# A change to a kernel

A Trainium2 kernel in Tile. Each change is traced through the code before it is run; then its result is given, and at the end why.

## The inputs

From the reference program:

~~~python
D_MODEL = 2048
BATCH = 1
SEQ = 256
DEPTH = 2
N_MIXERS = 2
N_CONV_LAYERS = (DEPTH + N_MIXERS - 1) // N_MIXERS
N_ATTN_LAYERS = DEPTH // N_MIXERS
CONV_WIDTH = 31
DIFF_HEADS = 8
DIFF_HEAD_DIM = D_MODEL // (2 * DIFF_HEADS)
DIFF_V_DIM = 2 * DIFF_HEAD_DIM
D_FF = 4 * D_MODEL
ROPE_THETA = 10000.0
Q_BLOCK = 128
DEEPNORM_ALPHA = (2.0 * DEPTH) ** 0.25
DEEPNORM_BETA = (8.0 * DEPTH) ** -0.25
LN_EPS = 1e-5
RMS_EPS = 1e-5
LAMBDA_PARAM_STD = 0.1
MAX_POS_OFFSET = 1024
kernel_name = "hybrid_conformer_conv_diff_attn_deepnorm_adaln"
~~~

The reference program's inputs, by name, type and shape:

~~~text
x: float32 [1, 256, 2048]
c: float32 [1, 2048]
positions: int32 [1, 256]
ada_w: float32 [2, 2048, 12288]
ada_b: float32 [2, 12288]
ln_mix_g: float32 [2, 2048]
ln_mix_b: float32 [2, 2048]
ln_ffn_g: float32 [2, 2048]
ln_ffn_b: float32 [2, 2048]
conv_pw1_w: float32 [1, 2048, 4096]
conv_pw1_b: float32 [1, 4096]
conv_dw_w: float32 [1, 31, 2048]
conv_dw_b: float32 [1, 2048]
conv_ln_g: float32 [1, 2048]
conv_ln_b: float32 [1, 2048]
conv_pw2_w: float32 [1, 2048, 2048]
conv_pw2_b: float32 [1, 2048]
attn_qkv_w: float32 [1, 2048, 6144]
attn_lq1: float32 [1, 128]
attn_lk1: float32 [1, 128]
attn_lq2: float32 [1, 128]
attn_lk2: float32 [1, 128]
attn_subln_g: float32 [1, 256]
attn_o_w: float32 [1, 2048, 2048]
mlp_w1: float32 [2, 2048, 8192]
mlp_b1: float32 [2, 8192]
mlp_w2: float32 [2, 8192, 2048]
mlp_b2: float32 [2, 2048]
~~~

## The kernel

This version passes the check below. Parts that the changes do not touch are left out, as marked.

~~~python
import math
from contextlib import ExitStack
import numpy as np
import concourse.bass as bass
import concourse.tile as tile
from concourse import mybir
from concourse._compat import with_exitstack
from concourse.masks import make_identity
F32 = mybir.dt.float32
F32R = mybir.dt.float32r
I32 = mybir.dt.int32
AF = mybir.ActivationFunctionType
# ... lines 13 to 15 left out
P = 128
D = 2048
S = 256
NT = S // P
KC = D // P
DFF = 4 * D
NG = 512
CW = 31
# ... lines 24 to 35 stand in the diff
AHEAD = 4
POOL_LO = (3,)
U_WAIT = 2
# ... lines 39 to 44 left out
GF_USE = (2,0,1,1)
ACT_B = (0, 2)
ACT_Q = (0,2)
# ... lines 48 to 61 stand in the diff
RMS_EPS = 1e-5
LAMBDA_INIT = 0.8 - 0.6 * math.exp(-0.3 * 1)
NEG = -1e30
SH_M, SC_M, G_M, SH_F, SC_F, G_F = range(6)
# ... lines 66 to 72 left out
def trunk(
    ctx: ExitStack,
    tc: tile.TileContext,
    x, c, positions, ada_w, ada_b, ln_mix_g, ln_mix_b, ln_ffn_g, ln_ffn_b,
    conv_pw1_w, conv_pw1_b, conv_dw_w, conv_dw_b, conv_ln_g, conv_ln_b,
    conv_pw2_w, conv_pw2_b, attn_qkv_w, attn_lq1, attn_lk1, attn_lq2, attn_lk2,
    attn_subln_g, attn_o_w, mlp_w1, mlp_b1, mlp_w2, mlp_b2, inv_freq, out,
):
    nc = tc.nc
    const = ctx.enter_context(tc.tile_pool(name="const", bufs=1))
    big = ctx.enter_context(tc.tile_pool(name="big", bufs=1))
    wraw = ctx.enter_context(tc.tile_pool(name="wraw", bufs=N_RAW))
    wsp = ctx.enter_context(tc.tile_pool(name="wsp", bufs=N_SP))
    work = ctx.enter_context(tc.tile_pool(name="work", bufs=2))
    small = ctx.enter_context(tc.tile_pool(name="small", bufs=2))
    dram = ctx.enter_context(tc.tile_pool(name="dram", bufs=2, space=bass.MemoryType.DRAM))
    early = ExitStack()
    araw = early.enter_context(tc.tile_pool(name="araw", bufs=2))
    econv = early.enter_context(tc.tile_pool(name="econv", bufs=1))
# ... lines 92 to 95 left out
    def tp_tile(name):
        return ps_tp[0].tile([P, 512], F32, tag="tp", name=name)
    def mm_bank(name):
        return ps_mm.tile([P, NG], F32, tag="mm", name=name)
    ident = const.tile([P, P], F32, name="ident")
    make_identity(nc, ident)
    ones = const.tile([P, P], F32, name="ones")
# ... lines 103 to 106 left out
        nc.gpsimd.tensor_tensor(dst, src, neg_half.broadcast_to([P, n]), op=ALU.pow)
    def load_rows(rows_list, name, queue=None):
        rt = work.tile([P, P], F32, tag="S", name=f"rows_{name}", bufs=3)
        o = 0
        for r in rows_list:
            (queue or nc.scalar).dma_start(rt[o:o + r.shape[0], :], r)
            o += r.shape[0]
        return rt[:o, :]
    def as_cols(rt, name):
        n = rt.shape[0]
        pt = tp_tile(f"pt_{name}")
# ... lines 118 to 123 left out
    c_rows = load_rows([vec_rows(c[0])], "c", nc.sync)
    adab0_rows = load_rows([vec_rows(ada_b[0])], "adab0")
    vtok = big.tile([P, NT, D], F32, tag="uTl", name="vtok")
# ... lines 127 to 139 stand in the diff
    nc.vector.tensor_tensor(cond, cond, cT, op=ALU.mult)
    condr = const.tile([P, KC, 32], F32, tag="early1", name="condr")
    nc.vector.tensor_copy(condr, cond.unsqueeze(2).broadcast_to([P, KC, 32]))
    z = big.tile([P, NT, D], F32, name="z")
    ticks, put_off, trailing = [0], [], []
    def defer(n, fn):
        put_off.append((ticks[0] + n, fn))
    def tick(n=1):
        ticks[0] += n
        due = [f for d, f in put_off if d <= ticks[0]]
        put_off[:] = [(d, f) for d, f in put_off if d > ticks[0]]
        for f in due:
            f()
        flush()
    def flush():
        while trailing:
            trailing.pop(0)()
    adab = []
# ... lines 158 to 190 stand in the diff
                nc.tensor.matmul(pt[:, f:f + 1], lhsT=st["acc"][:, f * P:(f + 1) * P], rhs=ones[:, 0:1],
                                 start=True, stop=True)
            nc.vector.tensor_tensor(m[:, f0:f0 + nf], pt[:, :nf], adab[i][:, v * KC + f0:v * KC + f0 + nf],
                                    op=ALU.add)
            if f0 + nf == KC:
                mods[(i, v)] = m
        def row(kc):
            wv = st[kc // per]
            if kc == 0 and w > NG:
                pool, tag = ((econv, "acc0") if f0 == 0 else (work, "bc_gb"))
                st["acc"] = pool.tile([P, 2 * NG], F32, tag=tag, name=f"aacc_{i}_{v}_{f0}", bufs=1)
            elif kc == 0:
                st["acc"] = work.tile([P, NG], F32, tag="C", name=f"aacc_{i}_{v}_{f0}")[:, :w]
            if kc == 0:
                nc.vector.tensor_scalar(st["acc"], wv[:, 0, :], cond[:, 0:1], None, ALU.mult)
            else:
                nc.vector.scalar_tensor_tensor(st["acc"], wv[:, kc % per, :], cond[:, kc:kc + 1],
                                               st["acc"], ALU.mult, ALU.add)
        def step(a):
            if a not in st:
                st[a] = load(a)
            for kc in range(a * per, (a + 1) * per):
                row(kc)
            if kc == KC - 1:
                defer(DVE_WAIT, finish)
        loads = [lambda a=a: st.update({a: load(a)}) for a in range(KC // per)]
        if first:
            return loads, [[lambda kc=kc: row(kc) for kc in range(a * per, (a + 1) * per)]
                           for a in range(KC // per)], finish
# ... lines 220 to 226 stand in the diff
                nc.tensor.transpose(out=pt[:, f * P:(f + 1) * P], in_=st["rows"][:, f * P:(f + 1) * P],
                                    identity=ident)
            mf = m[:, f0:f0 + nf]
            nc.vector.tensor_reduce(mf, pt[:, :w].rearrange("p (f r) -> p f r", f=nf)[:, :, 0::32], axis=AX.X,
                                    op=ALU.add)
            nc.vector.tensor_tensor(mf, mf, adab[i][:, v * KC + f0:v * KC + f0 + nf], op=ALU.add)
            if f0 + nf == KC:
                mods[(i, v)] = m
        def step(a):
            wv = st.pop(a, None)
            if wv is None:
                wv = load(a)
            if a == 0:
                st["ps"] = ps_ada.tile([P, NG], F32, tag="ada", name=f"aps_{i}_{v}_{f0}")[:, :w]
            for kc in range(a * per, (a + 1) * per):
                r = 32 * (kc % 4)
                nc.tensor.matmul(st["ps"][r:r + 32, :], lhsT=condr[:, kc, :], rhs=wv[:, kc % per, :],
                                 start=(kc < 4), stop=(kc >= KC - 4))
            if kc == KC - 1:
                st["rows"] = work.tile([P, NG], F32, tag="A", name=f"arow_{i}_{v}_{f0}")[:, :w]
                nc.scalar.copy(st["rows"], st["ps"])
                if not first:
                    defer(2, finish)
        steps = [lambda a=a: step(a) for a in range(KC // per)]
        if first:
            return [lambda a=a: st.update({a: load(a)}) for a in range(KC // per)], steps, finish
        if apart:
            return [lambda a=a: st.update({a: load(a)}) for a in range(KC // per)], steps
        return steps
    def ada_steps(i, v, q0=0, m=None):
        st = {}
        c0, nr = q0 * NG, 32 * (4 - q0)
        def step(kc):
            w = wraw.tile([P, 2048], F32, tag="raw", name=f"adaw_{i}_{v}_{kc}")[:, c0:]
# ... lines 261 to 267 left out
            if kc == KC - 1:
                st["m"] = m or mod_tile(i, v)
                def sums():
                    ps = tp_tile(f"adps_{i}_{v}")
                    for q in range(q0, 4):
                        nc.tensor.matmul(ps[32 * (q - q0):32 * (q - q0) + 32, :], lhsT=ones[:, 0:32],
                                         rhs=st["acc"][:, q * NG - c0:(q + 1) * NG - c0], start=True, stop=True)
                    rows = work.tile([P, NG], F32, tag="bc_b2", name=f"adrow_{i}_{v}", bufs=1)
                    nc.scalar.copy(rows[:nr, :], ps[:nr, :])
                    defer(COL_WAIT, lambda: columns(rows))
                def columns(rows):
                    pt = tp_tile(f"adpt_{i}_{v}")
# ... lines 280 to 283 left out
                        nc.vector.tensor_tensor(st["m"][:, 4 * q:4 * q + 4],
                                                pt.rearrange("p (j n) -> p j n", j=4)[:, :, 32 * (q - q0)],
                                                adab[i][:, v * KC + 4 * q:v * KC + 4 * q + 4], op=ALU.add)
# ... lines 287 to 307 stand in the diff
    for iv in [(1, SC_M), (1, SH_M), (1, G_M), (1, SC_F), (1, SH_F), (1, G_F)]:
        ada_q.extend(ada_steps(*iv))
    def pump_ada(n):
# ... lines 311 to 327 stand in the diff
        hi = big.tile([P, KC, S], F32R, tag=tag + "h", name=name + "_hi")
        lo = big.tile([P, KC, S], F32R, tag=tag + "l", name=name + "_lo")
        return hi, lo
    def put_split(pair, c0, n, s0, ns, src, eng=None, trail=False):
# ... lines 332 to 334 left out
        nc.scalar.copy(h, src)
        def low():
            (eng or nc.vector).tensor_tensor(l, src, h.bitcast(F32), op=ALU.subtract)
        if trail:
            trailing.append(low)
        else:
            low()
    def to_featT(src, pair, mul, add, name, c2s):
        pts = {}
        for c2 in c2s:
            pts[c2] = tp_tile(f"{name}_t{c2}")
            for j in range(2):
                cc = 2 * c2 + j
                for t in range(NT):
                    nc.tensor.transpose(out=pts[c2][:, j * S + t * P: j * S + (t + 1) * P],
                                        in_=src[:, t, cc * P:(cc + 1) * P], identity=ident)
        def rest():
            for c2, pt in pts.items():
                h32 = work.tile([P, 2, S], F32, tag="B", name=f"{name}_h{c2}")
                for j in range(2):
                    cc = 2 * c2 + j
                    if j == 0:
                        nc.vector.tensor_scalar(h32[:, j, :], pt[:, j * S:(j + 1) * S],
                                                mul[:, cc:cc + 1], add[:, cc:cc + 1], ALU.mult, ALU.add)
                    else:
                        nc.scalar.activation(h32[:, j, :], pt[:, j * S:(j + 1) * S], AF.Identity,
                                             scale=mul[:, cc:cc + 1], bias=add[:, cc:cc + 1])
                put_split(pair, 2 * c2, 2, 0, S, h32)
        return rest
# ... lines 364 to 383 left out
    def load_raw(src, name):
        raw = wraw.tile([P, 2048], F32, tag="raw", name=f"w_{name}")
# ... lines 386 to 405 left out
    def mm_parts(pss, pair, parts, kc0, first, last):
        hi, lo = pair
        for a, (wh, wl) in enumerate(parts):
            kc = kc0 + a
            for t in range(NT):
                xh = hi[:, kc, t * P:(t + 1) * P]
                xl = lo[:, kc, t * P:(t + 1) * P]
                nc.tensor.matmul(pss[t], lhsT=xh, rhs=wh, start=(kc == first), stop=False)
                nc.tensor.matmul(pss[t], lhsT=xh, rhs=wl, start=False, stop=False)
                nc.tensor.matmul(pss[t], lhsT=xl, rhs=wh, start=False, stop=(kc == last))
    jobs, halves, split = [], [], []
    def add_group(key, pair, srcs, lead=False, tail=False, pump=None, start=None, pre_t=None, on_t=None,
# ... lines 418 to 423 left out
        per = srcs[0].shape[1]
        for blk in blocks:
            if only is not None and blk[0] not in only:
                continue
            first = blk[0] == 0
# ... lines 429 to 436 left out
    def fetch(n):
        while len(split) < min(n, len(halves)):
            name, src, q, pump, eng = halves[len(split)]
            if q == 0:
                raws["raw"] = wraw.tile([P, 2048], F32, tag="raw", name=f"w_{name}")
# ... lines 442 to 447 left out
            per = src.shape[1] // 2
# ... lines 449 to 453 left out
    def run_jobs():
        banks, h = {}, 0
        for n, job in enumerate(jobs):
# ... lines 457 to 460 left out
            key, nk = job["key"], job["nk"]
            if job["kc0"] == 0:
                banks[key] = [mm_bank(f"{key}_ps{t}") for t in range(NT)]
            pss = banks[key]
            def half(j, t):
                steps = []
# ... lines 467 to 491 left out
            else:
                fetch(h + 4)
                tail = []
                for t in range(NT):
                    if job["between"]:
                        job["between"](GF_USE[2 * t])
                    for j in range(4):
# ... lines 499 to 502 left out
                        steps = half(j, [t])
                        if steps and t == 0:
                            tail = steps[0]() or []
                            nxt = jobs[n + 1] if n + 1 < len(jobs) else None
# ... lines 507 to 529 left out
    def wtiles(w2d, k0, nk, n0, width=NG):
# ... lines 531 to 547 left out
    def normalise(src, t, mv, rs, nb, js=range(4), on_act=False):
# ... lines 549 to 554 left out
    def gate_bcast(m, name):
        if late:
            gb = late["pool"].tile([P, D], F32, tag="gb", name=name)
        else:
            gb = ux[:, :D]
        pt = tp_tile(f"{name}_p")
        nc.tensor.transpose(out=pt[:KC, :P], in_=m, identity=ident)
        rows = work.tile([P, P], F32, tag="S", name=f"{name}_r", bufs=3)[:KC, :]
        nc.scalar.copy(rows, pt[:KC, :P])
        mem = dram.tile([KC, P], F32, tag="gate", name=f"{name}_d")
        nc.sync.dma_start(mem, rows)
        nc.sync.dma_start(gb, mem.rearrange("k p -> (k p)").partition_broadcast(P))
        return gb
    def bc_row(row, name, bt=None):
        if bt is None:
            bt = work.tile([P, NG], F32, tag="bc_b2", name=name, bufs=1)
# ... lines 571 to 576 left out
            gbr = work.tile([P, 2, NG], F32, tag="bc_gb", name=f"{name}_gb{q}", bufs=1)
# ... lines 578 to 587 left out
    def base_bias(gb, b2, name, step, b_row=None):
# ... lines 589 to 592 left out
                gbr = work.tile([P, 2, NG], F32, tag="bc_gb", name=f"{name}_br{q}", bufs=1)
# ... lines 594 to 601 left out
        for q in range(1, 4):
            defer(step * q, lambda q=q: quarter(q))
    def add_gated(ps, gb, t, q, name):
        sl = slice(q * NG, (q + 1) * NG)
        tmp = work.tile([P, NG], F32, tag="C", name=name)
        nc.vector.tensor_tensor(tmp, ps, gb[:, sl], op=ALU.mult)
        nc.vector.tensor_tensor(z[:, t, sl], z[:, t, sl], tmp, op=ALU.add)
    def stats_tile(name):
        return [small.tile([P, 4, 6], F32, tag=f"st{t}", name=f"{name}_st{t}") for t in range(NT)]
    def h_scalars(g, b, sc, sh, scale, name):
        mul = small.tile([P, KC], F32, tag="hmul", name=f"{name}_mul", bufs=2)
        add = small.tile([P, KC], F32, tag="hadd", name=f"{name}_add", bufs=2)
        if g is None:
            nc.vector.tensor_scalar(mul, sc, 1.0, None, ALU.add)
            return mul, sh
        s1 = small.tile([P, KC], F32, tag="hs1", name=f"{name}_s1", bufs=2)
        nc.vector.tensor_scalar(s1, sc, 1.0, None, ALU.add)
        nc.vector.scalar_tensor_tensor(mul, g, 1.0 / scale, s1, ALU.mult, ALU.mult)
        nc.vector.tensor_tensor(add, b, s1, op=ALU.mult)
        nc.vector.tensor_tensor(add, add, sh, op=ALU.add)
# ... lines 622 to 647 stand in the diff
                op=ALU.mult)
            cs[j]["dg", n].append(w)
    def conv_products(j, n):
        cs[j]["ps", n] = ps = tp_tile(f"cv_{j}_{n}")
# ... lines 652 to 658 stand in the diff
        nc.scalar.activation(cs[j]["v", n], cs[j]["ps", n][:, :S], AF.Identity,
                             bias=cv["dwb"][:, 2 * j + n:2 * j + n + 1])
    def conv_tok(j, n):
        ch = 2 * j + n
        pt = tp_tile(f"vt_{ch}")
        for t in range(NT):
            nc.tensor.transpose(out=pt[:, t * P:(t + 1) * P], in_=cs[j]["v", n][:, t * P:(t + 1) * P],
                                identity=ident)
        nc.scalar.copy(vtok[:, :, ch * P:(ch + 1) * P], pt[:, :S].rearrange("p (t n) -> p t n", t=NT))
    def conv_stats(j, n):
# ... lines 669 to 689 stand in the diff
                nc.tensor.transpose(out=pa[:, o:o + P], in_=ut[t][:, cc * P:(cc + 1) * P], identity=ident)
                nc.tensor.transpose(out=pg[:, o:o + P], in_=ut[t][:, 256 + cc * P:256 + (cc + 1) * P],
                                    identity=ident)
        nc.vector.memset(u[:, :, 0:PAD], 0.0)
        nc.vector.memset(u[:, :, UW - 1:], 0.0)
        for cc in range(2):
            ch = 2 * j + cc
            sg = work.tile([P, S], F32, tag="S", name=f"sg_{j}_{cc}", bufs=3)
            nc.scalar.activation(sg, pg[:, cc * S:(cc + 1) * S], AF.Sigmoid,
                                 bias=cv["pw1b"][:, KC + ch:KC + ch + 1], scale=1.0)
            nc.vector.scalar_tensor_tensor(u[:, cc, PAD:PAD + S], pa[:, cc * S:(cc + 1) * S],
                                           cv["pw1b"][:, ch:ch + 1], sg, ALU.add, ALU.mult)
# ... lines 702 to 709 stand in the diff
    def conv_vectors():
        convc = as_cols(small_rows["conv"], "conv")
        cv.update(pw1b=convc[:, 0:32], dwb=convc[:, 32:48], clng=convc[:, 48:64], clnb=convc[:, 64:80])
    def tap_columns():
        nc.gpsimd.memset(wct, 0.0)
        pt = tp_tile("wct_p")
# ... lines 716 to 720 left out
        for b in range(4):
            for r in range(4):
                n4 = (CW - r + 3) // 4
                dst = wcv[32 * r:32 * r + 32, :, :n4, :, b]
                src = ptv[32 * b:32 * b + 32, :, r::4, :]
                if b:
                    nc.scalar.copy(dst, src)
# ... lines 728 to 730 left out
    def other_vectors(n):
        if n == 0:
            adab.append(as_cols(small_rows["adab1"], "adab1"))
        elif n == 1:
            cv.update(lnc=as_cols(small_rows["ln"], "ln"))
        elif n == 2:
            cv.update(b1c=as_cols(small_rows["b1"], "b1"))
        else:
            cv.update(subg=as_cols(small_rows["subg"], "subg"))
            nc.vector.tensor_scalar(cv["subg"], cv["subg"], 1.0 - LAMBDA_INIT, None, ALU.mult)
# ... lines 741 to 745 left out
    ada_load, ada_step, ada_end = [], [], []
    for f0, nf in SLICES:
        sc = ada_slice_dve_steps(0, SC_M, f0, nf, m_sc)
        sh = ada_slice_steps(0, SH_M, f0, nf, m_sh, True)
        for a in range(len(sc[0])):
# ... lines 751 to 762 stand in the diff
            name, src = w_src[n_w[0]]
            w_raw.append((load_raw(src, name), name))
            n_w[0] += 1
    def split_half():
        if w_raw:
            raw, name = w_raw[0]
            q = n_w[1]
            w_parts.append(split_raw(raw[q], f"{name}_{q}"))
            n_w[1] = 1 - q
            if q:
                w_raw.pop(0)
                load_w()
    later = []
    def pending():
        fns = later[:]
        later.clear()
        for f in fns:
            f()
    def ada_pair(s):
        rows, sh_step = ada_step[s].pop(0)
        n = len(rows) // 2
        for f in rows[:n]:
            f()
        sh_step()
        def rest():
            for f in rows[n:]:
                f()
            for _ in range(2):
                if ada_load:
                    ada_load.pop(0)()
        later.append(rest)
    def alpha_x(q):
        sl = slice(q * NG, (q + 1) * NG)
# ... lines 796 to 821 stand in the diff
    while ada_step[0]:
        ada_pair(0)
        pending()
# ... lines 825 to 866 stand in the diff
        rows = work.tile([P, NG], F32, tag="bc_b2", name="pw2b", bufs=1)[0:4]
        with tc.issue_after(raws["dma"].ins):
            nc.sync.dma_start(rows, conv_pw2_b[0].rearrange("(q n) -> q n", n=NG))
        hl = work.tile([P, 2, NG], F32R, tag="X", name="pw2b_hl", bufs=3)[0:4]
        nc.scalar.copy(hl[:, 0, :], rows)
        nc.vector.tensor_tensor(hl[:, 1, :], rows, hl[:, 0, :].bitcast(F32), op=ALU.subtract)
        one = small.tile([4, 4], F32R, tag="one4", name="one4", bufs=1)
        nc.scalar.copy(one, ident[0:4, 0:4])
        bias0.update(hl=hl, one=one)
# ... lines 876 to 958 stand in the diff
    for t in range(NT):
        nc.vector.bn_aggr(mv[:, t, :], vst[t])
    nc.vector.tensor_scalar(rs, mv[:, :, 1], LN_EPS, None, ALU.add)
    inv_sqrt(rs, rs, NT)
    nc.vector.scalar_tensor_tensor(nb, mv[:, :, 0], -1.0, rs, ALU.mult, ALU.mult)
    for q in range(4):
# ... lines 965 to 970 stand in the diff
        y = work.tile([P, 2, S], F32, tag="B", name=f"swy_{c2}")
        for j in range(2):
            cc = 2 * c2 + j
            for t in range(NT):
                nc.tensor.transpose(out=pt[:, j * S + t * P: j * S + (t + 1) * P],
                                    in_=vtok[:, t, cc * P:(cc + 1) * P], identity=ident)
        for j in range(2):
            cc = 2 * c2 + j
            nc.scalar.activation(y[:, j, :], pt[:, j * S:(j + 1) * S], AF.Silu,
                                 scale=cv["clng"][:, cc:cc + 1], bias=cv["clnb"][:, cc:cc + 1])
        put_split(oT, 2 * c2, 2, 0, S, y)
    for c2 in range(3):
        swish(c2)
    fill(FILL[3])
    for c2 in range(3, 8):
        defer(max(1, c2 - 3), lambda c2=c2: swish(c2))
# ... lines 987 to 996 left out
    def out_proj(pair, w2d, gate, name, pump, at_end, start=None, hold=False, on_pool=((),) * 4, bias=None):
# ... lines 998 to 1005 left out
        def add(q, **kw):
            add_group(f"{name}_{q}", pair, wtiles(w2d, 0, KC, q * NG), tail=(q == 3), pump=pump,
                      start=start if q == 0 else None, on_t=on_t(q), on_pool=on_pool[q],
                      bias=bias and bias(q), **kw)
        for q in range(4):
            if not hold:
                add(q)
            elif q < 2:
# ... lines 1014 to 1018 left out
            add(3)
    n_t2 = [0]
# ... lines 1021 to 1030 stand in the diff
    def ada_between(n):
        for _ in range(n):
            if gf_use:
                gf_use.pop(0)()
# ... lines 1035 to 1037 left out
    out_proj(lambda: oT, conv_pw2_w[0], gate0, "pw2", pump_t2, lambda st, t: ln_t(st, t, ALPHA, "lnm0"),
# ... lines 1039 to 1041 left out
    def mlp(i, ln_g, ln_b, gcol, bcol, pump, at_end, start=None, mid=None):
        gate, sc, cur = {}, {}, {}
        st = stats_tile(f"mlp{i}")
        def begin():
            if start is not None:
                start()
            cur["hT"] = hT_pair("hT", f"hm{i}")
# ... lines 1049 to 1054 left out
        def start_gate():
            need((i, G_F))
            gate["gb"] = gate_bcast(mods[(i, G_F)], f"gbm{i}")
            base_bias(gate["gb"], mlp_b2[i], f"basem{i}", 5, ln_b)
# ... lines 1059 to 1067 left out
        for q in range(4):
            for g in range(4):
                n0 = q * D + g * NG
                def on_t1(t, ps, q=q, g=g, n0=n0):
                    us = work.tile([P, NG], F32, tag="A", name=f"us_{i}_{q}_{g}_{t}")
                    nc.scalar.copy(us, ps)
                    uT = cur["uT"]
                    def rest():
# ... lines 1076 to 1080 left out
                        f0 = i * 64 + n0 // P
                        nc.vector.tensor_tensor(r, pt.rearrange("p (a n) -> p a n", a=4),
                                                cv["b1c"][:, f0:f0 + 4].unsqueeze(2).broadcast_to([P, 4, P]), op=ALU.add)
# ... lines 1084 to 1086 left out
                first = q == 0 and g == 0
                add_group(f"w1_{i}_{q}_{g}", lambda: cur["hT"], wtiles(mlp_w1[i], 0, KC, n0), pump=pump, lead=first,
                          start=(lambda q=q: begin_q(q)) if g == 0 else None,
                          pre_t=pre_t if first else None, on_t=on_t1, prep=prep if first else None,
                          between=ada_between if first and i == 0 else None)
            for n in range(4):
                def on_t2(t, ps, q=q, n=n):
                    add_gated(ps, gate["gb"], t, n, f"w2g_{i}_{q}_{n}_{t}")
                    if q == 3:
                        nc.vector.bn_stats(st[t][:, n, :], z[:, t, n * NG:(n + 1) * NG])
                        if n == 3:
                            return at_end(st, t)
                add_group(f"w2_{i}_{q}_{n}", lambda: cur["uT"], wtiles(mlp_w2[i], q * KC, KC, n * NG), pump=pump,
# ... lines 1100 to 1107 stand in the diff
    def close_early():
        ada_between(4)
        early.close()
        ps_tp[0] = ctx.enter_context(tc.tile_pool(name="ps_tp2", bufs=4, space=PSUM))
        late["pool"] = ctx.enter_context(tc.tile_pool(name="late", bufs=1))
    n_ada0 = 7 * KC
    tiles_done = [0]
    def pump_slow():
# ... lines 1116 to 1123 left out
        while late and ada_q and n_ada0 - len(ada_q) < int(want + 1e-6):
# ... lines 1125 to 1127 left out
    at = {}
    def attn_tables():
# ... lines 1130 to 1137 left out
        at.update(cos=rope[:, 0], sinP=rope[:, 1], sinN=rope[:, 2])
# ... lines 1139 to 1141 left out
            ang = work.tile([P, 64], F32, tag="S", name=f"ang{t}{which}", bufs=3)
            nc.vector.tensor_scalar(ang, ivf, posf[:, t:t + 1], None, ALU.mult)
            kk = work.tile([P, 64], F32, tag="S", name=f"kk{t}_{which}", bufs=3)
# ... lines 1145 to 1147 left out
            rr = work.tile([P, 64], F32, tag="S", name=f"rr{t}_{which}", bufs=3)
# ... lines 1149 to 1158 left out
        lrow = work.tile([P, 4, HD], F32, tag="bc_gb", name="lrow", bufs=1)[0:1]
# ... lines 1160 to 1165 left out
        at["lam"] = const.tile([P, 1], F32, name="lam")
        def lam_sums():
            lpr = work.tile([P, 2, HD], F32, tag="S", name="lpr", bufs=3)[0:1]
# ... lines 1169 to 1178 left out
        at["mask"] = const.tile([P, 2 * P], F32, name="mask")
        nc.gpsimd.memset(at["mask"], 0.0)
        nc.gpsimd.affine_select(out=at["mask"], in_=at["mask"], pattern=[[-1, 2 * P]], compare_op=ALU.is_ge,
                                fill=NEG, base=P, channel_multiplier=1)
        steps = [positions_f]
# ... lines 1184 to 1207 left out
            p1 = work.tile([P, 4, P], F32, tag="A", name=f"rp1_{nm}{g}{t}")
# ... lines 1209 to 1222 left out
                    kv[nm] = work.tile([P, 4, S], F32, tag="X", name=f"{nm}T_{g}", bufs=3)
# ... lines 1224 to 1273 left out
            on = work.tile([P, 256], F32, tag="S", name=f"{nm}_on", bufs=3)
# ... lines 1275 to 1283 left out
            o32 = work.tile([P, 2, P], F32, tag="bc_gb", name=f"{nm}_o32", bufs=1)
# ... lines 1285 to 1288 left out
                nc.vector.tensor_scalar(o32[:, e, :], po[:, e * P:(e + 1) * P], cv["subg"][:, e:e + 1],
                                        None, ALU.mult)
            put_split(sc1["oT"], (2 * g + hh) * 2, 2, qb * P, P, o32, trail=True)
        return s1, s1b, s2, s3, s4
    plan = {False: ((4, 8, 12, 16), (5, 9, 13, 17), (7, 11, 15, 19), (10, 14, 18, 22), (13, 17, 21, 25)),
# ... lines 1294 to 1316 left out
    def last_ln(st, t):
        if t == 0:
            fin["gb"] = big.tile([P, 2, D], F32, tag="hTh", name="fin")
# ... lines 1320 to 1351 left out
def kernel(**inputs):
# ... lines 1353 to 1359 left out
    for name in _INS + ["inv_freq"]:
        a = np.ascontiguousarray(inputs[name])
        arrays[f"in_{name}_dram"] = a
        args.append(nc.dram_tensor(f"in_{name}_dram", a.shape, mybir.dt.from_np(a.dtype),
                                   kind="ExternalInput").ap())
    args.append(nc.dram_tensor("out_dram", (1, S, D), F32, kind="ExternalOutput").ap())
# ... lines 1366 to 1369 left out
~~~

## The check

Each version is built for the chip and then run in the instruction-level simulator with its race detector on. The run must end, and the outputs must be finite and agree with the reference within bounds. A version can fail by a data race, a semaphore race, a deadlock, NaN or inf, wrong values, a read of memory that it has not written, or a refusal by the build. The simulator fills memory that was never written with NaN and refuses most reads of bytes that still belong to an earlier tile. Tile gives a tile its slot at its first write; tiles of one tag take their slots in the order in which the code first writes them, while other ready work may be reordered; a deadlock over slots is found when the kernel is built. The race detector takes semaphore waits and drains, with what follows from them, as order. Queue order serves between TensorE's matmuls and transposes, except in the row-tile case below; on another engine it does not order a compute instruction's write after an earlier compute instruction's read, whatever the distance. It also counts as data races, when nothing orders them, two engines on one PSUM bank and 32-partition quadrant, reads included; two matmuls from different row tiles of one tiling mode into one bank and quadrant; and two Pool instructions in which different Q7 cores both read or both write the same 16 partitions, the cores being counted from each operand's start partition. A wait on an engine's compute instruction covers its earlier compute instructions. Most reads of SBUF or PSUM bytes last written under another tensor's name are refused, padding included.

## Change 1, to the kernel above

~~~diff
--- before.py
+++ after.py
@@ -24,12 +24,13 @@
 PAD = CW - 1
 HD = 128
 DEPTH = 2
-RES = (0, 1)
-ROT = (2, 3)
-ACC0 = 2
-SLICES = ((0, 2), (2, 4), (6, 4), (10, 4), (14, 2))
-ADA_T1 = 24
-FILL = (2, 1, 1, 2)
+NGRP = 8
+SLICES = ((0, 2), (2, 2), (4, 4), (8, 4), (12, 4))
+PAIR_AT = ((1, 3), (0, 2, 3, 5), (1, 4, 7, 10), (1, 4, 7, 10), ())
+END_AT = (5, 6, 12, 12, None)
+STAGE = ((9, 11), (13, 15), (16, 17), (18, 19), (20, 21), (22, 23), (24, 25), (26, 27))
+ADA_CONV = "DPDDPDDPDDPD"
+FILL = (1, 1, 2, 2)
 ADA_MLP = 66
 ADA_WO = 8
 ADA_T2 = 16
@@ -48,14 +49,13 @@
 END = ((2, 3), (0,), (1,), (3,), (0, 1, 2), ())
 CV_AT = 1
 OV_AT = 1
+AHEAD_ADA = 4
 SUM_WAIT = 4
 COL_WAIT = 1
 POOL_T2 = ((5,),(2,5),(2,5),())
 N_RAW = 4
 N_SP = 4
-SHIFT = ("act", "act", "act", "dve")
-END_ACT = (0, 3, 6, 9, 12, 15)
-CONV_AT = (4, 8, 12, 16, 20, 24, 28)
+ON_ACT = (0, 2, 3, 5, 6, 8, 9, 11, 13, 14)
 DVE_WAIT = 3
 ALPHA = (2.0 * DEPTH) ** 0.25
 LN_EPS = 1e-5
@@ -127,13 +127,14 @@
     taps = vtok[:4 * CW, 0, :NG]
     nc.scalar.dma_start(taps, conv_dw_w[0].rearrange("k (q c) -> (k q) c", q=4))
     small_rows = {}
+    rows_sb = work.tile([P, NG], F32, tag="bc_b2", name="small_rows", bufs=1)
     def load_small(n, name, vs):
         o = 0
         for v in vs:
             r = vec_rows(v)
-            nc.sync.dma_start(vtok[o:o + r.shape[0], 1, n * P:(n + 1) * P], r)
+            nc.sync.dma_start(rows_sb[o:o + r.shape[0], n * P:(n + 1) * P], r)
             o += r.shape[0]
-        small_rows[name] = vtok[:o, 1, n * P:(n + 1) * P]
+        small_rows[name] = rows_sb[:o, n * P:(n + 1) * P]
     cT = as_cols(c_rows, "c")
     cond = const.tile([P, KC], F32, name="cond")
     nc.scalar.activation(cond, cT, AF.Sigmoid)
@@ -158,33 +159,31 @@
     mods = {}
     def mod_tile(i, v):
         return const.tile([P, KC], F32, name=f"mod_{i}_{v}")
-    def ada_raw(name, first):
-        if pe_turn[0] > 0:
-            if pe_turn[0] % 3 == 0:
-                return ux[:, 2048:]
-        elif first:
-            n_raw[0] += 1
-            n = n_raw[0] % 6
-            if n in (2, 3):
-                return ux[:, (n - 2) * 2048:(n - 1) * 2048]
-            if n in (4, 5):
-                return wraw.tile([P, 2048], F32, tag="raw", name=name)
-        return araw.tile([P, 2048], F32, tag="araw", name=name)
-    n_raw, pe_turn = [0], [0]
+    def ada_raw(name):
+        homes = {"first": ("own", "own", ux[:, :2048], ux[:, 2048:], conv_x[:, :2048]),
+                 "conv": ("own", "weights"), "pw2": ("own", ux[:, 2048:], "own", conv_x[:, :2048])}[n_raw[1]]
+        home = homes[n_raw[0] % len(homes)]
+        n_raw[0] += 1
+        if not isinstance(home, str):
+            return home
+        pool, tag = (wraw, "raw") if home == "weights" else (araw, "araw")
+        return pool.tile([P, 2048], F32, tag=tag, name=name)
+    n_raw = [0, "first"]
     ux = big.tile([P, 4096], F32, tag="uTh", name="conv_ux")
-    def slice_tiles(i, v, f0, nf, first):
+    conv_x = econv.tile([P, 8 * (PAD + S + 1)], F32, name="conv_x")
+    def slice_tiles(i, v, f0, nf):
         n0, w = (v * KC + f0) * P, nf * P
         per = 2048 // w
         av = ada_w[i].rearrange("(kc p) n -> p kc n", p=P)
         def load(a):
-            t = ada_raw(f"aw_{i}_{v}_{f0}_{a}", first)
+            t = ada_raw(f"aw_{i}_{v}_{f0}_{a}")
             tv = t.rearrange("p (j n) -> p j n", n=w)
             nc.sync.dma_start(tv, av[:, per * a:per * (a + 1), n0:n0 + w])
             return tv
         return load, per, w
     def ada_slice_dve_steps(i, v, f0, nf, m, first=True):
         st = {}
-        load, per, w = slice_tiles(i, v, f0, nf, first)
+        load, per, w = slice_tiles(i, v, f0, nf)
         def finish():
             pt = tp_tile(f"apt_{i}_{v}_{f0}")
             for f in range(nf):
@@ -220,7 +219,7 @@
         return loads, [lambda a=a: step(a) for a in range(KC // per)]
     def ada_slice_steps(i, v, f0, nf, m, first=False, apart=False):
         st = {}
-        load, per, w = slice_tiles(i, v, f0, nf, first)
+        load, per, w = slice_tiles(i, v, f0, nf)
         def finish():
             pt = tp_tile(f"apt_{i}_{v}_{f0}")
             for f in range(nf):
@@ -287,21 +286,37 @@
                     mods[(i, v)] = st["m"]
                 defer(SUM_WAIT, sums)
         return [lambda kc=kc: step(kc) for kc in range(KC)]
-    ada_q, dve_loads, dve_q, pe_q = [], [], [], []
-    def add_dve(v, f0, m):
-        loads, steps = ada_slice_dve_steps(0, v, f0, 8, m, False)
-        dve_loads.extend(loads)
-        dve_q.extend(steps)
+    ada_q, ahead, later_ada = [], [], {"D": [], "P": []}
+    def add_later(eng, v, f0, m):
+        if eng == "D":
+            loads, steps = ada_slice_dve_steps(0, v, f0, 8, m, False)
+            later_ada["D"].extend(zip(loads, steps))
+        else:
+            for f in (f0, f0 + 4):
+                loads, steps = ada_slice_steps(0, v, f, 4, m, apart=True)
+                later_ada["P"].extend(zip(loads, steps))
     m_gm, m_scf, m_shf = mod_tile(0, G_M), mod_tile(0, SC_F), mod_tile(0, SH_F)
-    add_dve(G_M, 0, m_gm)
-    add_dve(G_M, 8, m_gm)
-    add_dve(SC_F, 0, m_scf)
-    add_dve(SC_F, 8, m_scf)
-    pe_loads = []
-    for f0 in range(0, KC, 4):
-        loads, steps = ada_slice_steps(0, SH_F, f0, 4, m_shf, apart=True)
-        pe_loads.extend(loads)
-        pe_q.extend(steps)
+    add_later("D", G_M, 0, m_gm)
+    add_later("P", G_M, 8, m_gm)
+    add_later("D", SC_F, 0, m_scf)
+    add_later("D", SC_F, 8, m_scf)
+    add_later("D", SH_F, 0, m_shf)
+    add_later("P", SH_F, 8, m_shf)
+    ada_seq = []
+    for e in ADA_CONV + "P" * sum(FILL) + "DDDDP" * 8:
+        if later_ada[e]:
+            ada_seq.append(later_ada[e].pop(0))
+    assert not any(later_ada.values()) and len(ada_seq) == 48
+    def ada_ahead():
+        if ada_seq:
+            load, step = ada_seq.pop(0)
+            load()
+            ahead.append(step)
+    def ada_next(n=1):
+        for _ in range(n):
+            if ahead:
+                ahead.pop(0)()
+                ada_ahead()
     m_gf = mod_tile(0, G_F)
     gf_load, gf_use = ada_slice_steps(0, G_F, 0, 4, m_gf, apart=True)
     ada_q.extend(ada_steps(0, G_F, 1, m_gf))
@@ -311,17 +326,6 @@
         for _ in range(n):
             if ada_q:
                 ada_q.pop(0)()
-    def pump_early(q, n=1):
-        for _ in range(n):
-            if q:
-                q.pop(0)()
-                if q is pe_q:
-                    load_pe()
-    def load_pe():
-        if pe_loads:
-            pe_turn[0] = 1 - pe_turn[0]
-            pe_loads.pop(0)()
-            pe_turn[0] = -pe_turn[0]
     def need(*ivs):
         assert all(iv in mods for iv in ivs), ivs
     def hT_pair(tag, name):
@@ -622,26 +626,25 @@
         return mul, add
     UW = PAD + S + 1
     XW = 2 * UW - 3
-    xs_buf = [ux[:, 0:4 * 2 * UW], econv.tile([P, 4 * 2 * UW], F32, name="conv_x")]
+    xs_buf = [ux[:, 0:4 * 2 * UW], conv_x]
     xs_buf = [x_.rearrange("p (b s) -> p b s", b=4) for x_ in xs_buf]
     u_buf = [ux[:, (4 + i) * 2 * UW:(5 + i) * 2 * UW].rearrange("p (n s) -> p n s", n=2) for i in range(3)]
     vst = [small.tile([P, KC, 6], F32, tag=f"vst{t}", name=f"vst{t}", bufs=1) for t in range(NT)]
     pw1v = conv_pw1_w[0].rearrange("(kc p) (h n) -> p kc h n", p=P, h=2)
     cs = [{} for _ in range(8)]
-    turn = {j: n for n, j in enumerate(ROT + RES + tuple(range(len(RES + ROT), 8)))}
     def conv_shift(j, bs=range(4)):
         u = cs[j]["u"].rearrange("p n s -> p (n s)")
         for b in bs:
             for r in range(4):
-                dst, src = xs_buf[turn[j] % 2][32 * r:32 * r + 32, b, :XW], u[32 * b:32 * b + 32, r:r + XW]
-                if (4 * b + r in END_ACT) if j == 7 else SHIFT[(r - b) % 4] == "act":
+                dst, src = xs_buf[j % 2][32 * r:32 * r + 32, b, :XW], u[32 * b:32 * b + 32, r:r + XW]
+                if 4 * b + r in ON_ACT:
                     nc.scalar.copy(dst, src)
                 else:
                     nc.vector.tensor_copy(dst, src)
     def conv_taps(j, n):
         cs[j]["dg", n] = []
         for hb in range(2):
-            w = work.tile([P, 16, 32], F32, tag="CB"[n], name=f"conv_w_{j}_{n}_{hb}")
+            w = work.tile([P, 16, 32], F32, tag="CBA"[(2 * j + n) % 3], name=f"conv_w_{j}_{n}_{hb}")
             nc.vector.tensor_tensor(
                 w, eye.unsqueeze(1).broadcast_to([P, 16, 32]),
                 wct[:, 2 * j + n, 4 * hb:4 * hb + 4].rearrange("p k b -> p (k b)").unsqueeze(2).broadcast_to([P, 16, 32]),
@@ -652,7 +655,7 @@
         for k4 in range(8):
             for b in range(4):
                 nc.tensor.matmul(ps[32 * b:32 * b + 32, :S], lhsT=cs[j]["dg", n][k4 // 4][:, (k4 % 4) * 4 + b, :],
-                                 rhs=xs_buf[turn[j] % 2][:, b, n * UW + 4 * k4:n * UW + 4 * k4 + S],
+                                 rhs=xs_buf[j % 2][:, b, n * UW + 4 * k4:n * UW + 4 * k4 + S],
                                  start=(k4 == 0), stop=(k4 == 7))
     def conv_out(j, n):
         cs[j]["v", n] = work.tile([P, S], F32, tag="S", name=f"vpe_{j}_{n}", bufs=3)
@@ -669,21 +672,12 @@
         ch = 2 * j + n
         for t in range(NT):
             nc.vector.bn_stats(vst[t][:, ch, :], vtok[:, t, ch * P:(ch + 1) * P])
-    def glu_copy(j, pss):
-        cs[j]["ut"] = []
-        for t in range(NT):
-            u_t = work.tile([P, NG], F32, tag="A", name=f"utok_{j}_{t}")
-            nc.scalar.copy(u_t, pss[t])
-            cs[j]["ut"].append(u_t)
     def glu(j):
         ut = cs[j]["ut"]
-        if turn[j] < len(u_buf):
-            u = u_buf[turn[j]]
-        else:
-            u = work.tile([P, 2, UW], F32, tag="X", name=f"u_{j}", bufs=3)
+        u = u_buf[j % 3]
         cs[j]["u"] = u
-        pa = tp_tile(f"pa_{j}")
-        pg = tp_tile(f"pg_{j}")
+        pa = mm_bank(f"pa_{j}")
+        pg = mm_bank(f"pg_{j}")
         for cc in range(2):
             for t in range(NT):
                 o = cc * S + t * P
@@ -702,8 +696,11 @@
     hT = hT_pair("hT", "h0")
     mul = small.tile([P, KC], F32, tag="hmul", name="h0_mul")
     m_sc, m_sh = mod_tile(0, SC_M), mod_tile(0, SH_M)
-    pss0 = {g: [mm_bank(f"pw1_{g}_ps{t}") for t in range(NT)] for g in RES}
-    accs = {g: [vtok[:, t, (ACC0 + r) * NG:(ACC0 + r + 1) * NG] for t in range(NT)] for r, g in enumerate(ROT)}
+    acc_sb = [work.tile([P, NT, NG], F32, tag="bc_gb", name="sums_0", bufs=1)]
+    acc_sb += [vtok[:, :, q * NG:(q + 1) * NG] for q in range(4)]
+    acc_sb += [work.tile([P, NT, NG], F32, tag="X", name=f"sums_{g}", bufs=3) for g in range(5, NGRP)]
+    for g in range(NGRP):
+        cs[g]["ut"] = [acc_sb[g][:, t, :] for t in range(NT)]
     wct = const.tile([P, KC, 8, 4], F32, name="wct")
     eye = const.tile([P, 32], F32, name="eye")
     cv = {}
@@ -751,12 +748,8 @@
             ada_load.extend([sc[0][a], sh[0][a]])
         ada_step.append([(sc[1][a], sh[1][a]) for a in range(len(sc[0]))])
         ada_end.append((sc[2], sh[2]))
-    order = [ROT + RES if nf == 2 else tuple(g for gs in zip(ROT, RES) for g in gs) for f0, nf in SLICES]
-    n_first = len(RES + ROT)
     w_src = [(f"pw1_{g}_{s}", pw1v[:, f0:f0 + nf, :, g * 256:(g + 4 // nf) * 256])
-             for s, (f0, nf) in enumerate(SLICES) for g in order[s][::4 // nf]]
-    w_src += [(f"pw1_{g}_{i}", pw1v[:, i:i + 4, :, g * 256:(g + 1) * 256])
-              for g in range(n_first, 8) for i in range(0, KC, 4)]
+             for s, (f0, nf) in enumerate(SLICES) for g in range(0, NGRP, 4 // nf)]
     w_raw, w_parts, n_w = [], [], [0, 0]
     def load_w():
         if n_w[0] < len(w_src):
@@ -796,26 +789,28 @@
         for t in range(NT):
             nc.scalar.activation(z[:, t, sl], z[:, t, sl], AF.Copy, scale=ALPHA)
     def end_ada(s):
-        f0, nf = SLICES[s]
         for f in ada_end[s]:
             f()
-        nc.vector.tensor_scalar(mul[:, f0:f0 + nf], m_sc[:, f0:f0 + nf], 1.0, None, ALU.add)
-        to_featT(z, hT, mul, m_sh, "h0", range(f0 // 2, (f0 + nf) // 2))()
-        later.extend([lambda q=q: alpha_x(q) for q in range(f0 // 4, (f0 + nf) // 4)])
+    def put_h(s, c2):
+        f0, nf = SLICES[s]
+        if 2 * c2 == f0:
+            nc.vector.tensor_scalar(mul[:, f0:f0 + nf], m_sc[:, f0:f0 + nf], 1.0, None, ALU.add)
+        to_featT(z, hT, mul, m_sh, "h0", [c2])()
+        if c2 % 2:
+            later.append(lambda: alpha_x(c2 // 2))
     def add_up(g, s, pss):
         for t in range(NT):
             if s == 0:
-                nc.scalar.copy(accs[g][t], pss[t])
+                nc.scalar.copy(cs[g]["ut"][t], pss[t])
             else:
-                nc.vector.tensor_tensor(accs[g][t], accs[g][t], pss[t], op=ALU.add)
+                nc.vector.tensor_tensor(cs[g]["ut"][t], cs[g]["ut"][t], pss[t], op=ALU.add)
     for _ in range(4):
         ada_load.pop(0)()
     for t in range(NT):
         nc.sync.dma_start(z[:, t, :], x[0, t * P:(t + 1) * P, :])
-    for _ in range(2):
+    for _ in range(4):
         load_w()
-    for _ in range(2):
-        ada_load.pop(0)()
+    ada_load.pop(0)()
     load_small(0, "conv", [conv_pw1_b[0], conv_dw_b[0], conv_ln_g[0], conv_ln_b[0]])
     adab.append(as_cols(adab0_rows, "adab0"))
     tap_columns()
@@ -825,42 +820,7 @@
     for _ in range(2):
         split_half()
     end_ada(0)
-    for s, (f0, nf) in enumerate(SLICES):
-        last = f0 + nf == KC
-        n_half = nf // 2 * n_first
-        nxt = 0 if last else len(ada_step[s + 1])
-        pair_at = {4: (0, 1, 2, 3) if n_half == 4 else (1, 3, 5, 7), 2: (2, 4), 0: ()}[nxt]
-        h = 0
-        for n, g in enumerate(order[s]):
-            pss = pss0[g] if g in RES else [tp_tile(f"pw1_{g}_{s}_ps{t}") for t in range(NT)]
-            k0, k1 = (0, KC - 1) if g in RES else (f0, f0 + nf - 1)
-            for q in range(nf // 2):
-                split_half()
-                mm_parts(pss, hT, w_parts.pop(0), f0 + 2 * q, k0, k1)
-                pending()
-                if h in pair_at:
-                    ada_pair(s + 1)
-                if nxt and h == (5 if nxt == 2 else n_half - 1):
-                    pending()
-                    end_ada(s + 1)
-                h += 1
-            if g in ROT:
-                later.append(lambda g=g, s=s, pss=pss: add_up(g, s, pss))
-                cs[g]["ut"] = accs[g]
-                if nf == 2:
-                    pending()
-            if last and n == 2:
-                glu(ROT[0])
-                glu_copy(RES[0], pss0[RES[0]])
-        if s == CV_AT:
-            conv_vectors()
-        if s == OV_AT:
-            load_small(1, "adab1", [ada_b[1]])
-            load_small(2, "b1", [mlp_b1[0], mlp_b1[1]])
-        if s == OV_AT + 1:
-            load_small(3, "ln", [ln_mix_g[0], ln_mix_b[0], ln_ffn_g[0], ln_ffn_b[0], ln_mix_g[1], ln_mix_b[1]])
-            load_small(0, "subg", [attn_subln_g[0]])
-    pending()
+    put_h(0, 0)
     gate0 = {}
     bias0 = {}
     def pw2_bias():
@@ -876,83 +836,89 @@
     plan = {}
     def at(n, fn, *args):
         plan.setdefault(n, []).append(lambda: fn(*args))
-    pairs = sorted(turn, key=turn.get)
-    for n, c in enumerate(CONV_AT):
+    for j, c in enumerate(STAGE):
         for e in range(2):
-            at(c + 2 * e + 2, conv_tok, pairs[n], e)
-            at(c + 2 * e, conv_products, pairs[n], e)
-    at(1, glu, pairs[1])
-    at(5, glu, pairs[2])
-    at(9, glu, pairs[3])
-    at(13, glu, pairs[4])
-    at(17, glu, pairs[5])
-    at(25, glu, pairs[6])
-    for n, c in enumerate(CONV_AT):
+            at(c[e] + 1, conv_out, j, e)
+    for j, c in enumerate(STAGE):
         for e in range(2):
-            at(c + 2 * e + 1, conv_out, pairs[n], e)
-            at(max(0, c + 2 * e - 3), conv_taps, pairs[n], e)
-            at(c + 2 * e + 3, conv_stats, pairs[n], e)
+            at(c[e] + 2, conv_tok, j, e)
+    for j, c in enumerate(STAGE):
+        at((4, 6)[j] if j < 2 else STAGE[j - 2][0], glu, j)
+    at(23, lambda: nc.scalar.activation(warm, ones[:, 0:1], AF.Silu))
+    for j, c in enumerate(STAGE):
+        for e in range(2):
+            at(c[e], conv_products, j, e)
+    for j, c in enumerate(STAGE):
         for b in range(4):
-            at(c - 4 + b if n < 6 else (c - 3, c - 2, c - 2, c - 1)[b], conv_shift, pairs[n], [b])
-    pw1 = {}
-    at(6, lambda: glu_copy(pairs[3], pss0[pairs[3]]))
-    at(10, lambda: glu_copy(4, pw1[4]))
-    at(16, lambda: glu_copy(5, pw1[5]))
-    at(24, lambda: glu_copy(6, pw1[6]))
+            at((5, 6, 7, 8)[b] if j == 0 else (9, 10, 11, 12)[b] if j == 1 else STAGE[j - 1][b // 2], conv_shift, j, [b])
+    for j, c in enumerate(STAGE):
+        for e in range(2):
+            at(c[e] - 2, conv_taps, j, e)
+            at(c[e] + 3, conv_stats, j, e)
     for n in range(4):
-        at((2, 3, 6, 7)[n], other_vectors, n)
-    at(29, pw2_bias)
+        at((0, 1, 2, 3)[n], other_vectors, n)
+    at(22, pw2_bias)
+    warm = small.tile([P, 1], F32, tag="warm", name="warm", bufs=1)
     def run_plan(n):
         for f in plan.pop(n, []):
             f()
-    for _ in range(2):
-        load_w()
-        dve_loads.pop(0)()
-    run_plan(0)
-    done = 0
-    for g in range(n_first, 8):
-        pw1[g] = [mm_bank(f"pw1_{g}_ps{t}") for t in range(NT)]
-        for h in range(8):
-            split_half()
-            n = 8 * (g - n_first) + h + 1
-            while done < ADA_T1 * n / 32:
-                dve_q.pop(0)()
-                done += 1
-                if done < ADA_T1 - 1:
-                    dve_loads.pop(0)()
-            mm_parts(pw1[g], hT, w_parts.pop(0), 2 * h, 0, KC - 1)
-            tick()
-            run_plan(n)
-    glu_copy(7, pw1[7])
-    for n in (33, 34):
-        run_plan(n)
-    assert not plan
-    for _ in range(3):
-        load_pe()
-    for e in range(2):
-        conv_taps(7, e)
-    glu(7)
-    conv_shift(7)
-    warm = small.tile([P, 1], F32, tag="warm", name="warm", bufs=1)
-    nc.scalar.activation(warm, ones[:, 0:1], AF.Silu)
+    for s, (f0, nf) in enumerate(SLICES):
+        last = f0 + nf == KC
+        h = 0
+        for g in range(NGRP):
+            pss = [mm_bank(f"pw1_{g}_{s}_ps{t}") for t in range(NT)]
+            for q in range(nf // 2):
+                split_half()
+                mm_parts(pss, hT, w_parts.pop(0), f0 + 2 * q, f0, f0 + nf - 1)
+                pending()
+                if h in PAIR_AT[s]:
+                    ada_pair(s + 1)
+                if not last and h >= END_AT[s]:
+                    n = h - END_AT[s] - 1
+                    if n < 0:
+                        pending()
+                        end_ada(s + 1)
+                    elif n < SLICES[s + 1][1] // 2:
+                        put_h(s + 1, SLICES[s + 1][0] // 2 + n)
+                if last:
+                    run_plan(h)
+                    if h in (2, 8, 9, 10):
+                        if h == 2:
+                            n_raw[:] = [0, "conv"]
+                        ada_ahead()
+                h += 1
+            later.append(lambda g=g, s=s, pss=pss: add_up(g, s, pss))
+        if not last:
+            pending()
+            for n in range(h - END_AT[s] - 1, SLICES[s + 1][1] // 2):
+                put_h(s + 1, SLICES[s + 1][0] // 2 + n)
+        if s == CV_AT:
+            conv_vectors()
+        if s == OV_AT:
+            load_small(1, "adab1", [ada_b[1]])
+            load_small(2, "b1", [mlp_b1[0], mlp_b1[1]])
+        if s == OV_AT + 1:
+            load_small(3, "ln", [ln_mix_g[0], ln_mix_b[0], ln_ffn_g[0], ln_ffn_b[0], ln_mix_g[1], ln_mix_b[1]])
+            load_small(0, "subg", [attn_subln_g[0]])
+    pending()
+    for n in range(len(ADA_CONV)):
+        run_plan(16 + n)
+        ada_next()
+        tick()
     first_part.__exit__(None, None, None)
+    n_raw[:] = [0, "pw2"]
     def fill(n):
         for _ in range(n):
-            pump_early(pe_q)
+            ada_next()
             tick()
+    conv_out(7, 1)
+    conv_tok(7, 0)
+    conv_stats(7, 0)
     fill(FILL[0])
-    for e in range(2):
-        conv_products(7, e)
-    for e in range(2):
-        conv_out(7, e)
+    conv_tok(7, 1)
+    conv_stats(7, 1)
     fill(FILL[1])
-    for e in range(2):
-        conv_tok(7, e)
-        conv_stats(7, e)
-    fill(1)
-    need((0, G_M))
-    gate0["gb"] = gate_bcast(mods[(0, G_M)], "gb0")
-    tick(10)
+    assert sorted(plan) == [28, 29, 30]
     mv = small.tile([P, NT, 2], F32, tag="cmv", name="cln_mv", bufs=1)
     rs = small.tile([P, NT], F32, tag="crs", name="cln_rs", bufs=1)
     nb = small.tile([P, NT], F32, tag="cnb", name="cln_nb", bufs=1)
@@ -965,6 +931,9 @@
         for t in range(NT):
             normalise(vtok, t, mv[:, t, :], rs[:, t:t + 1], nb[:, t:t + 1], [q], on_act=(t == 1 and q != 3))
     fill(FILL[2])
+    tick(10)
+    need((0, G_M))
+    gate0["gb"] = gate_bcast(mods[(0, G_M)], "gb0")
     oT = hT_pair("hT", "swish")
     def swish(c2):
         pt = tp_tile(f"sw_{c2}")
@@ -1021,10 +990,9 @@
     def pump_t2():
         n_t2[0] += 1
         if n_t2[0] == 1:
-            n_t2.extend([len(dve_q), len(pe_q)])
-        for q, n in ((dve_q, n_t2[1]), (pe_q, n_t2[2])):
-            while len(q) > max(0, n * (1 - n_t2[0] / ADA_T2)):
-                pump_early(q)
+            n_t2.append(len(ahead) + len(ada_seq))
+        while len(ahead) + len(ada_seq) > max(0, n_t2[1] * (1 - n_t2[0] / ADA_T2)):
+            ada_next()
         if n_t2[0] == GF_LOAD:
             gf_load[0]()
             gf_load[1]()
@@ -1100,8 +1068,7 @@
                           start=(lambda q=q: begin_w2(q)) if n == 0 else None,
                           tail=(q == 3 and n == 3), on_t=on_t2)
     def begin_late():
-        pump_early(dve_q, 100)
-        pump_early(pe_q, 100)
+        ada_next(100)
         while not all(iv in mods for iv in [(0, SC_F), (0, SH_F)]):
             tick()
         defer(LATE_AT, close_early)
~~~

### Trace

1. Hunks in order.
 - Constants: five new SLICES, PAIR_AT, END_AT, STAGE, ADA_CONV, FILL, ON_ACT.
 - `small_rows` move from `vtok` to a `work` tile, tag `bc_b2` (1 slot).
 - `ada_raw` picks homes by cycle: `araw`, `wraw`, views of `ux` and `conv_x`.
 - One queue `ada_seq` with `ahead` replaces `dve_q`/`pe_q`.
 - Conv buffers go by `j % 2` and `j % 3`; `conv_w` uses tags C, B, A; `glu` takes `mm` banks.
 - `acc_sb` puts sums in `bc_gb`, four `vtok` blocks and three X tiles.
 - `put_h`, `add_up`, `plan`, the single slice loop, the ADA_CONV loop, the fills, `pump_t2` and `begin_late` follow.

2. Weight order. SLICES are (0,2),(2,2),(4,4),(8,4),(12,4). `w_src` has 4+4+8+8+8 = 32 raws, 64 halves. The loop uses 8+8+16+16+16 = 64 parts. For nf = 2 each raw holds two groups, and `raw[q]` is group g+q, in step with `for g in range(NGRP)`. `start` at f0 and `stop` at f0+nf-1 close each group inside its slice.

3. First adaLN loads. There are 2+2+4+4+4 = 16 steps per vector, 32 loads. Five are issued first, homes own, own, ux low, ux high, conv_x. Pair 1 reads loads 0, 1, then 5, 6 go to the two `araw` slots. Pair 2 reads 2, 3, then 7, 8 go to both halves of `ux`. Pair 3 reads 4, 5, then 9, 10 go to conv_x and own. Each home is reloaded after its reader, because `rest` runs `rows[n:]` before `ada_load.pop(0)()`. Pairs number 2+2+4+4+4 = 16, so the queue empties at slice 3, h = 10.

4. Is `hT` ready for each slice? Slice 0: END_AT 5, put c2 = 1 at h = 6. Slice 1: end at 6, c2 = 2 at h = 7, and the tail `range(8-6-1, 2)` puts c2 = 3. Slice 2: end at 12, c2 = 4, 5 at 13, 14; slice 3: c2 = 6, 7. The trailing range there is (3, 2), empty. Pair `rest`s run in a `pending()` before each `end_ada`. `alpha_x(c2 // 2)` is queued only at odd c2, when both halves of that quarter have been transposed.

5. Sums and their bytes. Group 1 to 4 sums are `vtok` columns 0-511 up to 1536-2047. `taps` lay in columns 0-511, t = 0, but `tap_columns` is traced before slice 0. At the last slice `add_up(0)` runs at h = 2 and `glu(0)` at 4; `add_up(1)` at 4 and `glu(1)` at 6. `conv_tok(0,0)` first writes columns 0-127 at 11, after `glu(1)` read them. `conv_tok(2,0)` at 18 writes group 2's block, read at 9; `conv_tok(4,0)` at 22 against 13; `conv_tok(6,0)` at 26 against 16. `glu(7)` at 22 follows the final `pending()`.

6. Conv buffers. Shifts for pair 0 at 5-8, pair 1 at 9-12, pair 2 at 13 and 15, pair 3 at 16, 17. Pair 2 rewrites `xs_buf[0]` after products(0,1) at 11, and is complete before products(2,0) at 16. Pair 7 shifts at 24, 25, after products(5,1) at 21. `u_buf`: `glu(3)` at 13 reuses slot 0 after shifts 5-8; `glu(4)` at 16 slot 1 after 12; `glu(7)` at 22 slot 1 after shift(4) at 19. Widest product read is 287+28+256 = 571 = XW, all written. `u_buf` ends at column 7*574 = 4018, inside `ux`.

7. Slots: can a tag cycle arise? `conv_w` returns to a tag three channels later; products times end in unit steps, so taps of channel k+3 come at t(k)+1, after its reader. The first tag-A `arow` falls at ADA_CONV n = 10, plan 26, after products(7,0) in the same plan entry. X: `pw2b_hl` at 22 wants `sums_5`'s slot, read last by `glu(5)` at 18. `bc_b2`: `pw2b` at 22 follows the last `small_rows` read at plan 3. `bc_gb`: `sums_0` ends at h = 4, while the SC_F f0 = 8 accumulator starts after index 18. The sizes (4096 B for X and `bc_gb`, 2048 B for the rest) match earlier tenants.

8. PSUM. Where a `glu` falls in group g of slice 4, the mm order is pss(g), pa, pg, pss(g+1). `add_up(g)` reads only pss(g), and `glu` precedes pss(g+1) in trace order, so every release has a reader that depends on nothing later. The `glu` product takes one PSUM input, `pa`, with `sg` in SBUF, within the limit the Trainium skill states for VectorE. The bank count for `ps_mm` is left out; the earlier code held four.

9. `small_rows`. `subg` overwrites column block 0 after slice 2, and `conv_vectors` read it after slice 1. Each read is cut to the `o` rows written, under the same tile name.

10. Queue counts. ADA_CONV has 8 D and 4 P; then six P; then "DDDDP" supplies 24 D and 6 P: 32 + 16 = 48, so the assert holds. `ada_ahead` runs at h = 2, 8, 9, 10. Twelve steps, then fills 1+1+2, make 16: 8 D and 8 P. That completes G_M 0-7 by D and both P slices. `tick(10)` fires the last `finish`, so `need((0, G_M))` holds. Plan leaves 28 (out(7,1), tok(7,0)), 29 (tok(7,1), stats(7,0)) and 30 (stats(7,1)), as asserted, and each is called by hand.

11. Later homes. In "conv", own and weights alternate, and load i+4 follows step i. In "pw2", load 16 takes `araw` after step 12, 17 takes `ux[:, 2048:]` after all shifts and products, 19 takes conv_x after products at 27; the four-home cycle matches four in flight. `gb` uses `ux[:, :2048]`, disjoint.

12. Do the G_F loads break the cycle? There were 32 "pw2" loads, so they get own, ux high, own, conv_x. GF_LOAD is left out. At pump call 14 three steps remain and 45 still sits in ux high; at 15 only 47 in conv_x; at 16 none. A value of 14 or below would overwrite unread data. The printed lines do not settle it; ADA_T2 = 16 is the drain point.

13. Could SH_F be marked ready before its D half? Step 46 (D) runs by call 15 and 47 (P) at call 16. With a tick between them, both become due together, D first in `put_off`. If they shared a tick, P would lead by one; the printed pump, 30 steps over 16 calls, separates them, though where the ticks fall is left out.

14. Weighing. No certain fault appears. The riskiest access is the reuse of `ux` and `conv_x` as load homes; `ahead.pop(0)()` before `ada_ahead()` closes it for the main queue. GF_LOAD remains the open risk, which would give wrong values. The forecast is a pass.

Verdict before the run: it passes the check (chance of passing: 75 in 100).

### Result

The version read memory that it had not written, or went out of bounds.

~~~text
RuntimeError: Attempt to read data for sbuf tensor vst0_122 (id: 23) accessed memory that's partially uninitialized
~~~

## Trying a fix

The message names `vst0`, the t = 0 statistics tile, first read whole by `bn_aggr(mv[:, t, :], vst[t])`; `_122` and `id: 23` are only labels. Each `conv_stats(j, n)` fills channel 2j+n. The new `STAGE` gives pair 6 (24, 25), so `at(c[e] + 3, conv_stats, j, e)` files `conv_stats(6, 1)` under 28. The ADA_CONV loop calls `run_plan(16 + n)` for twelve n, ending at 27. Entries 28 to 30 are replaced by five hand calls, all for pair 7, so channel 13 is never written in `vst0` or `vst1`. Step 10 lists 28 without that call, and the assert compares only keys. The repair must supply it after `conv_tok(6, 1)`, which runs at 27. Next to the other entry-28 calls keeps the planned order; no other call is left out.

~~~diff
--- before.py
+++ after.py
@@ -914,4 +914,5 @@
     conv_out(7, 1)
     conv_tok(7, 0)
+    conv_stats(6, 1)
     conv_stats(7, 0)
     fill(FILL[0])
~~~

With the added call all sixteen channels of both statistics tiles are written before `bn_aggr`. It reads `vtok` columns 1664 to 1791, written by `conv_tok(6, 1)`, and needs no new tile or PSUM bank. The three plan keys remain, so the assert still holds. The first fault may have hidden a later one: the left-out GF_LOAD value and the reuse of `ux` and `conv_x` in the pw2 stage are the main remaining risks. A pass is likelier than not. Chance of passing: 80 in 100.

The patched version passed the check.

The run confirms the cause: with `conv_stats(6, 1)` added, the statistics are complete and no second fault shows in the check, though the patched version was not run on a chip. The patch cures the fault. It adds the missing writer in its planned place, adds no order beyond what that work needs, and gives up no part of the change.

## Why change 1 failed

The rule that decides is in the check: a version can fail by a read of memory that it has not written, and `bn_aggr` reads every channel slot. The kernel before the change had the same read, but it ran its plan out and ended with `assert not plan`, so no planned call could be lost. From the code a chip is harmed too: `bn_aggr` would fold leftover bytes into every token's mean and variance (not run).

The trace in hindsight. Step 10 failed: "Plan leaves 28 (out(7,1), tok(7,0)), 29 (tok(7,1), stats(7,0)) and 30 (stats(7,1)), as asserted, and each is called by hand." The entries were taken from pair 7 alone, as the handwritten calls suggested. Counting `conv_stats` executions gives 15 against the 16 slots that `bn_aggr` reads, all from printed lines.

Step 6 has a smaller error: `products(5,1)` falls at 23, not 21, since `STAGE[5] = (22, 23)`. The order still holds, because pair 7 shifts at 24 and 25. In step 7, "The first tag-A `arow`" is true only from the ADA_CONV loop on: `ada_slice_steps` also writes one for each SH_M slice. The last of these is read in `end_ada(4)` in slice 3, before the first tag-A `conv_w` at plan 11, so no slot is at risk.

Step 12's open risk over GF_LOAD is not a fault of this run. The patched version leaves those lines unchanged and passed the check.

To carry over. When a staged plan's last entries are replaced by handwritten calls, list every function that each leftover entry holds, earlier pairs included, and count the writers against the slots the final read covers. An assert on the plan's keys does not show that their contents were run.
